# A change to a kernel

A Trainium2 kernel in raw Bass. Each change is traced through the code before it is run; then its result is given, and at the end why.

## The inputs

From the reference program:

~~~python
D_MODEL = 1024
BATCH = 1
SEQ = 512
DEPTH = 2
CHUNK = 64
Q_BLOCK = 128
NORM_EPS = 1e-6
ROPE_THETA = 500000.0
A_HEADS = 8
A_KV_HEADS = 2
A_HEAD_DIM = 64
IDX_HEADS = 4
IDX_DIM = 64
TOPK_MAX = 256
ROT_DIM = A_HEAD_DIM // 4
B_HEADS = 8
B_HEAD_DIM = 64
B_LEFT_CHUNKS = 8
B_MAX_REL = 128
C_HEADS = 4
C_HEAD_DIM = 128
C_CONV = 4
A_WIDTH = A_HEADS * A_HEAD_DIM
A_KV_WIDTH = A_KV_HEADS * A_HEAD_DIM
B_WIDTH = B_HEADS * B_HEAD_DIM
C_WIDTH = C_HEADS * C_HEAD_DIM
BRANCH_WIDTH = 512
N_BRANCH = 3
IN_SPLITS = (A_WIDTH, A_KV_WIDTH, A_KV_WIDTH, IDX_HEADS * IDX_DIM, IDX_DIM, IDX_HEADS, A_WIDTH,
             B_WIDTH, B_WIDTH, B_WIDTH, B_WIDTH,
             C_WIDTH, C_WIDTH, C_WIDTH, C_HEADS, C_HEADS, C_WIDTH, C_WIDTH,
             N_BRANCH * D_MODEL)
IN_WIDTH = sum(IN_SPLITS)
kernel_name = 'hybrid_dsa_chunkattn_mlstm_block'
_drawn_inputs = setup_inputs
def setup_inputs(seed: int = 0) -> dict:
    key = jax.random.key(seed)
    ks = jax.random.split(key, 13)
    f32 = jnp.float32
    x = jax.random.normal(ks[0], (BATCH, SEQ, D_MODEL), f32)
    norm_g = 1.0 + 0.01 * jax.random.normal(ks[1], (DEPTH, D_MODEL), f32)
    w_in = jax.random.normal(ks[2], (DEPTH, D_MODEL, IN_WIDTH), f32) * D_MODEL ** -0.5
    b_in = 0.01 * jax.random.normal(ks[3], (DEPTH, IN_WIDTH), f32)
    f_bias = jax.random.uniform(ks[4], (DEPTH, C_HEADS), f32, 3.0, 6.0)
    conv_w = jax.random.normal(ks[5], (DEPTH, C_CONV, 2 * C_WIDTH), f32) * C_CONV ** -0.5
    conv_b = 0.01 * jax.random.normal(ks[6], (DEPTH, 2 * C_WIDTH), f32)
    rel_bias = 0.1 * jax.random.normal(ks[7], (DEPTH, B_HEADS, 2 * B_MAX_REL + 1), f32)
    c_norm_w = 1.0 + 0.01 * jax.random.normal(ks[8], (DEPTH, C_WIDTH), f32)
    w_branch = jax.random.normal(ks[9], (DEPTH, N_BRANCH, BRANCH_WIDTH, D_MODEL), f32) * BRANCH_WIDTH ** -0.5
    w_out = jax.random.normal(ks[10], (DEPTH, D_MODEL, D_MODEL), f32) * D_MODEL ** -0.5
    final_g = 1.0 + 0.01 * jax.random.normal(ks[11], (D_MODEL,), f32)
    return {'x': x, 'norm_g': norm_g, 'w_in': w_in, 'b_in': b_in, 'f_bias': f_bias, 'conv_w': conv_w,
            'conv_b': conv_b, 'rel_bias': rel_bias, 'c_norm_w': c_norm_w, 'w_branch': w_branch,
            'w_out': w_out, 'final_g': final_g}
def setup_inputs(seed=0):
    import zlib
    import numpy as np
    out = dict(_drawn_inputs(seed))
    spreads = {}
    factors = {'norm_g': 4.762, 'conv_b': 8.0, 'rel_bias': 8.0, 'c_norm_w': 8.0, 'final_g': 5.656}
    for name, (base, spread) in spreads.items():
        noise = np.random.default_rng([zlib.crc32(name.encode()), seed]).standard_normal(out[name].shape)
        drawn = base * np.exp(spread * noise) if base else spread * noise
        out[name] = __import__('jax').numpy.asarray(drawn.astype(out[name].dtype))
    for name, factor in factors.items():
        out[name] = (out[name] * factor).astype(out[name].dtype)
    return out
~~~

## The kernel

This version passes the check below. Parts that the changes do not touch are left out, as marked.

~~~python
from contextlib import ExitStack
import concourse.bass as bass
from concourse import mybir
F32 = mybir.dt.float32
F32R = mybir.dt.float32r
BF16 = mybir.dt.bfloat16
ALU = mybir.AluOpType
ACT = mybir.ActivationFunctionType
P = 128
DEPTH, SEQ, D = 2, 512, 1024
NT = SEQ // P
DC = D // P
HEADS, HD = 8, 64
IDX_HEADS = 4
TOPK = 128
CH = 4
BR = 4
# ... lines 18 to 21 left out
U_IQ, U_IK, U_SMALL, U_AK, U_AV, U_AQ = 0, 2, 3, 4, 5, 6
U_BQ, U_BK, U_BV, U_CQ, U_CK, U_CV, U_AZ, U_BZ, U_CO, U_CZ = 10, 14, 18, 22, 26, 30, 34, 38, 42, 46
PROJ = 50
MIX = DC * 6
UNITS = PROJ + MIX + DC
U_OUT = PROJ + MIX
PASSES = 3 * DC
FREE = 1
SLOTS = 2
RAW = 4
RAW_USES = [(UNITS - s + RAW - 1) // RAW for s in range(RAW)]
C_GATE, C_NORM, C_CONVB, C_CONVW, C_CNORM, C_FBIAS, PCOLS = PROJ, 74, 82, 90, 122, 126, 128
K_ID, K_CHUNK, K_CAUSAL, K_COS, K_SIN, K_SEL, KCOLS = 0, 128, 256, 384, 896, 1408, 1920
ROUNDS = {5: 4, 6: 4, 7: 4, 8: 2, 9: 2, 10: 2, 11: 2, 12: 4, 13: 4, 14: 4, 15: 4, 16: 2}
def schedule():
    seq = []
# ... lines 38 to 44 left out
        for back, kind in ((1, "exp"), (2, "turn_p"), (3, "values")) if mlstm else ((3, "turn_p"), (2, "exp"), (4, "values")):
            if len(flying) >= back and flying[-back] is not None:
                seq.append((kind, flying[-back]))
    def flush():
        for _ in range(3):
            push(None)
        flying.clear()
    def units(a, b):
        seq.extend(("unit", u) for u in range(a, b))
    def index(t):
        for h in range(IDX_HEADS):
# ... lines 56 to 64 stand in the diff
    units(3, 5)
    seq.append(("turn_iw", 0))
    seq.append(("rope", U_AK))
    index(1)
    work = [("topk", (t, r, r + 1)) for t in (1, 2, 3) for r in range(TOPK // 8)]
    for u in range(5, 17):
# ... lines 71 to 83 left out
    first = 17
    n, late, rows = 0, [], -1
    for u in range(first, 38):
# ... lines 87 to 89 left out
        while n < upto:
            push(n)
            if work:
                if work[0][1][0] > 1 and work[0][1][1] == 0:
# ... lines 94 to 100 stand in the diff
            n += 1
            if k == 1:
                seq.extend(late)
                late = []
# ... lines 105 to 150 left out
    return interleave(seq)
CUT = ("cut", None)
def interleave(steps):
    seq, groups = [], [[]]
# ... lines 155 to 161 stand in the diff
                to = (2 * i + 1) * PASSES // (2 * len(groups))
                if to > at:
                    seq.append(("passes", (step[1], at, to)))
                    at = to
# ... lines 166 to 168 left out
            groups = [[]]
# ... lines 170 to 175 left out
    return {s: n for n, s in enumerate(steps)}, len(steps)
SCORE_USE, SCORE_USES = order("index", "scores")
SPARE_USE, SPARE_USES = order("turn_iw", "turn_v", "z_a", "z_b", "z_c", "turn_c", "out_gate")
SPARE_USES += 2
# ... lines 180 to 186 stand in the diff
    if n < 64:
        return "b", (n - 32) // NT, n % NT
    return "c", (n - 64) // NT, n % NT
def group(n):
# ... lines 191 to 197 stand in the diff
        def at(name, shape, dt, offset):
            return nc.alloc_sbuf_tensor_at(name, shape, dt, offset=offset)
        def region(size):
            a = cursor[0]
# ... lines 202 to 204 left out
        def sb(name, shape, dt=F32):
            size = mybir.dt.size(dt)
            for s in shape[1:]:
                size *= s
            return at(name, shape, dt, region(size))
        ROW = SEQ * 4
        xT = sb("xT", [P, DC, SEQ])
        h_hi = sb("h_hi", [P, DC, SEQ], F32R)
        h_lo = sb("h_lo", [P, DC, SEQ], F32R)
# ... lines 214 to 220 left out
        iq = at("iq", [P, 2, SEQ], F32, r1 + 6 * ROW)
# ... lines 222 to 224 left out
        r2 = region(24 * ROW + 64)
# ... lines 226 to 229 left out
        yb_lo = at("yb_lo", [P, BR, SEQ], F32R, r2 + 4 * ROW)
        r3 = r2 + 12 * ROW
        cv = at("cv", [P, NT, CH, P + 1], F32, r3)
        cq = at("cq", [P, CH, SEQ], F32, r3 + 4 * ROW + 64)
# ... lines 234 to 239 stand in the diff
        att["c"] = at("att_c", [P, NT, CH * P], F32, r4)
        merged_hi = at("merged_hi", [P, DC, SEQ], F32R, r4)
        stage = at("stage", [P, NT, D], F32, r4)
        MASK_AT = {1: 0, 2: 256, 3: 640}
# ... lines 244 to 251 left out
        consts = sb("consts", [P, KCOLS])
        ones = sb("ones", [P, SEQ])
        ident_b = sb("ident_b", [P, P], BF16)
        causal_b = sb("causal_b", [P, P], BF16)
        par_next = sb("par_next", [P, PCOLS])
# ... lines 257 to 263 stand in the diff
        norm = sb("norm", [P, SEQ])
        log1p = source = norm[0:CH, :]
        sel_r = sb("sel_r", [36, CH * P], F32R)
        decay_r = sb("decay_r", [36, 1280], F32R)
        pad = sb("pad", [P, 2, SEQ + 4])
# ... lines 269 to 281 left out
        tok = sb("tok", [P, NT])
# ... lines 283 to 285 left out
        ident = consts[:, K_ID:K_ID + P]
# ... lines 287 to 289 left out
        acc = [psum("acc0"), psum("acc1")]
        ps_s = [psum("ps_s0"), psum("ps_s1")]
        ps_t = [psum("ps_t0"), psum("ps_t1")]
        ps_o = psum("ps_o")
        spare = psum("spare")
# ... lines 295 to 301 stand in the diff
        const_ready, ones_ready, par_done = sem("const_ready"), sem("ones_ready"), sem("par_done")
        sq_ready, mean_ready, std_ready = sem("sq_ready"), sem("mean_ready"), sem("std_ready")
        hf_ready, h_hi_ready, h_even, h_odd = sem("hf_ready"), sem("h_hi_ready"), sem("h_even"), sem("h_odd")
        tok_ready, spread_ready = sem("tok_ready"), sem("spread_ready")
        spare_full, spare_free = sem("spare_full"), sem("spare_free")
        evac, roped, conv_sum, conv_tanh, conv_done = (
            sem("evac"), sem("roped"), sem("conv_sum"), sem("conv_tanh"), sem("conv_done"))
        small_ready, score_part = sem("small_ready"), sem("score_part")
        score_full, score_free = sem("score_full"), [sem("score_free0"), sem("score_free1")]
        max_ready, prob_ready = sem("max_ready"), sem("prob_ready")
        turn_full, turn_free = sem("turn_full"), [sem("turn_free0"), sem("turn_free1")]
        out_full, out_free = sem("out_full"), sem("out_free")
        z_ready, gated_ready, y_hi_ready, y_ready = sem("z_ready"), sem("gated_ready"), sem("y_hi_ready"), sem("y_ready")
        neg_abs, log_ready, rows_ready, rows_hi = sem("neg_abs"), sem("log_ready"), sem("rows_ready"), sem("rows_hi")
# ... lines 316 to 322 stand in the diff
        held = {"pe": sem("pe_held"), "dve": sem("dve_held"), "pool": sem("pool_held")}
        def hold(eng, name):
            eng.sem_inc(held[name], 1)
# ... lines 326 to 334 stand in the diff
            def full(n):
                return w_full[bass.ds(n, 1), :, :].rearrange("a p (k c) -> (a p) k c", c=P)
            with sp.Fori(0, DEPTH) as l:
                sp.wait_ge(par_done, l * 3 + FREE)
                sp.dma_start(par_next[:], params_in[bass.ds(l, 1), :, :].rearrange("a p c -> (a p) c")).then_inc(params_in_s, 16)
# ... lines 340 to 344 left out
                with sp.Fori(0, DC // 2) as i:
                    for b in range(12):
                        j, b6 = b // 6, b % 6
                        if b6 < 3:
                            src = full(l * 82 + i * 6 + (PROJ + j * 3 + b6))
                        else:
                            src = w_mix[bass.ds(l * 24 + i * 6 + (j * 3 + b6 - 3), 1), :, :].rearrange("a p (k c) -> (a p) k c", c=P)
# ... lines 352 to 355 left out
            for t in range(NT):
                sp.wait_ge(post_x, 2 * t + 2)
                sp.dma_start(out[t * P:(t + 1) * P, :], stage[:, t, :]).then_inc(out_s, 16)
            sp.wait_ge(out_s, 16 * NT)
        @block.gpsimd
        def _(pool):
            pool.memset(ones[:], 1.0).then_inc(ones_ready, 1)
            pool.memset(pad[:], 0.0).then_inc(ones_ready, 1)
            pool.memset(decay_r[:].bitcast(F32), 0.0).then_inc(ones_ready, 1)
            pool.sem_inc(split_full, RAW)
            for free in (*acc_free, spare_free, *score_free, *turn_free, out_free, mix_f, mix_ready, par_done):
                pool.sem_inc(free, FREE)
            def split(l, u, slot, raw, nk):
                pool.wait_ge(w_hi_done, l * UNITS + u + 1)
# ... lines 370 to 383 stand in the diff
                with pool.Fori(0, DC // RAW) as i:
                    for b in range(RAW):
# ... lines 386 to 394 stand in the diff
                    last = pe.transpose(ps_s[c % 2][:, t * P:(t + 1) * P], stage[:, t, c * P:(c + 1) * P], ident)
                last.then_inc(pre_t, 1)
            pe.wait_ge(pre_x, DC)
            pe.wait_ge(ones_ready, 3)
            pe.wait_ge(const_ready, 3)
            pe.transpose(spare[:, 0:P], ident, ident).then_inc(acc_full, SLOTS)
            def product(l, u, slot, uses, hi, lo, nk, first=0, to=PASSES, per_chunk=None):
                if first == 0:
                    pe.wait_ge(w_hi_done, l * UNITS + u + 1)
                    pe.wait_ge(acc_free[slot], l * (UNITS // 2) + uses + FREE)
                for i in range(first, min(to, 3 * nk)):
                    if i == 2 * nk:
                        pe.wait_ge(split_full, l * UNITS + u + (RAW + 1))
                    k = i // 2 if i < 2 * nk else i - 2 * nk
                    if per_chunk and i < 2 * nk and i % 2 == 0:
                        per_chunk(k)
                    w, x = (w_lo, hi) if i >= 2 * nk else (w_hi, lo if i % 2 else hi)
                    last = pe.matmul(acc[slot][:, :], w[:, slot, k, :], x[:, k, :], start=(i == 0), stop=(i == 3 * nk - 1))
                if to == PASSES:
                    last.then_inc(acc_full, 1)
# ... lines 415 to 424 stand in the diff
                use = SCORE_USE[step]
# ... lines 426 to 439 stand in the diff
                        hold(pe, "pe")
                        for t in range(NT):
                            last = pe.transpose(spare[:, t * IDX_HEADS:(t + 1) * IDX_HEADS],
                                                iw_row[:, t * P:(t + 1) * P], ident[0:IDX_HEADS, 0:IDX_HEADS])
                        last.then_inc(spare_full, 1)
                    elif kind == "turn_v":
                        use_spare(l, step)
                        pe.wait_ge(evac, evacs(l, n))
# ... lines 448 to 450 left out
                    elif kind == "index":
                        t, h = n
                        bank = scores_bank(l, step)
                        pe.wait_ge(roped, l * ROPES + ROPE[("rope", U_IK)] + 1)
                        b = h % 2 * HD
                        pe.matmul(bank[:, 0:(t + 1) * P], iq[b:b + HD, h // 2, t * P:(t + 1) * P],
                                  ik[b:b + HD, 0:(t + 1) * P], start=True, stop=True).then_inc(score_full, 1)
# ... lines 458 to 529 left out
                    elif kind == "out_gate":
                        use_spare(l, step)
                        pe.wait_ge(evac, evacs(l, U_CO + n))
# ... lines 533 to 535 left out
                with pe.Fori(0, DC) as j:
                    for b in range(3):
                        product(l, j * 6 + (PROJ + b), b % 2, j * 3 + (PROJ // 2 + b // 2), h_hi, h_lo, DC)
                    for b, (hi, lo) in enumerate(((ya_hi, ya_lo), (yb_hi, yb_lo), (yc_hi, yc_lo))):
                        pe.wait_ge(y_ready, l * 12 + 4 * b + 4)
                        product(l, j * 6 + (PROJ + 3 + b), (3 + b) % 2, j * 3 + (PROJ // 2 + (3 + b) // 2), hi, lo, BR)
                product(l, U_OUT, 0, U_OUT // 2, merged_hi, merged_lo, DC, per_chunk=
                        lambda k: pe.wait_ge(mix_ready, l * DC + (k + 1 + FREE)))
                product(l, U_OUT + 1, 1, U_OUT // 2, merged_hi, merged_lo, DC)
# ... lines 545 to 552 stand in the diff
                    pe.wait_ge(post_x, n - 1)
                t, half = n // 2, n % 2
                for c in range(4):
                    last = pe.transpose(ps_s[n % 2][:, c * P:(c + 1) * P], xT[:, half * 4 + c, t * P:(t + 1) * P], ident)
# ... lines 557 to 566 stand in the diff
            def high_part(l, first, b, nk=DC):
                raw, slot = b % RAW, b % SLOTS
                act.wait_ge(raw_full[raw], (l * RAW_USES[raw] + first // RAW + (b // RAW + 1)) * 16 if isinstance(first, int)
                            else (l * RAW_USES[raw] + first[1] + (b // RAW + 1)) * 16)
                at_u = first if isinstance(first, int) else first[0]
                act.wait_ge(acc_full, l * UNITS + at_u + (b + 1))
                act.activation(w_hi[:, slot, 0:nk, :], w_raw[:, raw, 0:nk, :], ACT.Copy).then_inc(w_hi_done, 1)
# ... lines 574 to 589 stand in the diff
                    act.wait_ge(acc_full, l * UNITS + n + (SLOTS + 1))
                    src, free = acc[n % 2][:, :], acc_free[n % 2]
                    bias, half = par[:, n:n + 1], par_half[:, n:n + 1]
                    if U_AZ <= n < U_CO or n >= U_CZ:
# ... lines 594 to 600 left out
                        act.activation(z_tile(zn, 1), src, ACT.Identity, bias=bias).then_inc(z_ready, 1)
                        act.wait_ge(z_ready, l * 12 + zn + 1)
                        act.sem_inc(free, 1)
                        act.sem_inc(evac, 1)
                        return
                    if U_CO <= n < U_CZ:
                        act.wait_ge(gated_ready, l * 12 + 8)
                        if n >= U_CO + 2:
                            act.wait_ge(og_used, l * CH + n - U_CO - 1)
                        act.activation((z_tanh, z)[n % 2][:, :], src, ACT.Tanh, bias=half, scale=0.5).then_inc(evac, 1)
                        act.wait_ge(evac, evacs(l, n))
                        act.sem_inc(free, 1)
# ... lines 613 to 620 stand in the diff
                    elif U_AQ <= n < U_BQ:
                        dst, scale, bias = aq[:, n - U_AQ, :], HD ** -0.5, par_eighth[:, n:n + 1]
                    elif U_BQ <= n < U_BK:
                        dst, scale, bias = bq[:, n - U_BQ, :], HD ** -0.5, par_eighth[:, n:n + 1]
                    elif U_BK <= n < U_BV:
                        dst = bk[:, n - U_BK, :]
                    else:
                        dst = pad[:, n % 2, 3:3 + SEQ]
                        if n == U_AV:
                            act.wait_ge(h_even, (l + 1) * (DC // 2))
                            act.wait_ge(h_odd, (l + 1) * (DC // 2))
                        elif U_CQ <= n - 2 < U_CV:
                            act.wait_ge(conv_sum, l * 8 + n - 2 - U_CQ + 1)
                        elif n - 2 >= U_BV:
                            act.wait_ge(spare_full, l * SPARE_USES + SPARE_USE[("turn_v", n - 2)] + 3)
                    act.activation(dst, src, ACT.Identity, bias=bias, scale=scale).then_inc(evac, 1)
                    act.wait_ge(evac, evacs(l, n))
                    act.sem_inc(free, 1)
                for kind, n in SEQUENCE:
                    step = (kind, n)
                    if kind == "unit":
# ... lines 642 to 647 stand in the diff
                            dst = av[:, :, :]
                        else:
                            dst = bv[:, :, (n - U_BV) * P:(n - U_BV + 1) * P] if n < U_CQ else cv[:, :, n - U_CV, 0:P]
                        act.activation(dst, spare[:, :].rearrange("p (t c) -> p t c", t=NT), ACT.Copy).then_inc(spare_free, 1)
                    elif kind == "conv_gate":
                        act.wait_ge(conv_sum, l * 8 + n + 1)
                        act.activation(z_tanh[:, :], turn[:, :], ACT.Tanh, scale=0.5).then_inc(conv_tanh, 1)
# ... lines 655 to 705 left out
                    elif kind == "turn_c":
                        act.wait_ge(rows_ready, l + 1)
                        act.activation(decay_r[0:CH, :], decay[:, :], ACT.Copy).then_inc(rows_hi, 1)
                        act.activation(run_max[:, :], run_max[:, :], ACT.Exp, scale=-1.0).then_inc(floor_ready, 1)
                    elif kind == "deviation":
                        act.wait_ge(var_ready, l + 1)
                        act.activation(dev[:, :, :], dev[:, :, :], ACT.Sqrt).then_inc(dev_ready, 1)
                act.wait_ge(y_ready, l * 12 + 12)
                with act.Fori(0, DC // 2) as i:
                    for j in range(2):
                        for b in range(3):
                            act.wait_ge(acc_full, l * UNITS + i * 12 + (PROJ + 6 * j + b + SLOTS + 1))
                            if b == 0:
                                act.wait_ge(mix_f, l * DC + i * 2 + (j + FREE))
                            act.activation(prob[:, b, :], acc[b % 2][:, :], ACT.Tanh,
                                           bias=par_half[:, bass.ds(i * 2 + (C_GATE + DC * b + j), 1)], scale=0.5).then_inc(gate_ready, 1)
                            act.wait_ge(gate_ready, l * 24 + i * 6 + (3 * j + b + 1))
                            act.sem_inc(acc_free[b % 2], 1)
                            high_part(l, (i * 12, i * 3), PROJ + 6 * j + b + 2, DC if b == 0 else BR)
                        high_part(l, (i * 12, i * 3), PROJ + 6 * j + 5, BR)
                        high_part(l, (i * 12, i * 3), PROJ + 6 * j + 6)
                        act.wait_ge(mix_f, l * DC + i * 2 + (j + 1 + FREE))
                        act.activation(merged_hi[:, bass.ds(i * 2 + j, 1), :], gated[:, :].rearrange("p (a n) -> p a n", a=1), ACT.Copy,
# ... lines 729 to 736 stand in the diff
                act.wait_ge(post_t, n + 1)
                act.activation(stage[:, n // 2, n % 2 * SEQ:(n % 2 + 1) * SEQ], ps_s[n % 2][:, :], ACT.Copy).then_inc(post_x, 1)
        @block.vector
        def _(dve):
            count = [0]
            def link(ins):
                count[0] += 1
                ins.then_inc(chain, 1)
# ... lines 745 to 752 stand in the diff
                    link(dve.tensor_tensor(turn[:, :], xT[:, c, :], xT[:, c, :], ALU.mult))
                    ins = dve.tensor_tensor(norm[:, :], norm[:, :], turn[:, :], ALU.add)
                    link(ins) if c < DC - 1 else ins.then_inc(sq_ready, 1)
            PRE = count[0]
            count[0] = 0
            def norms(n):
                dve.wait_ge(spare_full, n * SPARE_USES + 1)
                dve.tensor_scalar(tok[:, :], spare[:, 0:NT], 1.0 / D, EPS, ALU.mult, ALU.add).then_inc(mean_ready, 1)
                dve.wait_ge(std_ready, n + 1)
                dve.reciprocal(tok[:, :], tok[:, :]).then_inc(tok_ready, 1)
                dve.wait_ge(tok_ready, n + 1)
                dve.tensor_tensor(turn[:, :].rearrange("p (t q) -> p t q", t=NT), ident.unsqueeze(1).broadcast_to([P, NT, P]),
                                  tok[:, :].unsqueeze(2).broadcast_to([P, NT, P]), ALU.mult).then_inc(spread_ready, 1)
                dve.sem_inc(spare_free, 1)
# ... lines 767 to 789 stand in the diff
                        dve.tensor_scalar(i_row[:, :], src[32:32 + CH, :], par[32:32 + CH, n:n + 1], None, ALU.add)
                        dve.tensor_scalar(f_row[:, :], src[64:64 + CH, :], par[64:64 + CH, n:n + 1],
                                          par[64:64 + CH, C_FBIAS:C_FBIAS + 1], ALU.add, ALU.add)
                        link(dve.tensor_scalar(iw_row[:, :], src[0:IDX_HEADS, :], par[0:IDX_HEADS, n:n + 1],
                                               HD ** -0.5 * IDX_HEADS ** -0.5, ALU.add, ALU.mult))
                        dve.sem_inc(acc_free[n % 2], 1)
                        dve.sem_inc(small_ready, 1)
                    elif kind == "turn_iw":
                        dve.wait_ge(spare_full, l * SPARE_USES + SPARE_USE[step] + 3)
                        link(dve.tensor_copy(iw[:, :, :], spare[:, 0:NT * IDX_HEADS].rearrange("p (t h) -> p t h", t=NT)))
                        dve.sem_inc(spare_free, 1)
# ... lines 801 to 806 stand in the diff
                        link(dve.tensor_tensor(turn[:, :], turn[:, :], sin, ALU.mult))
                        link(dve.tensor_tensor(t, t, cos, ALU.mult))
                        dve.tensor_tensor(t, t, turn[:, :], ALU.add).then_inc(roped, 1)
                        dve.wait_ge(roped, l * ROPES + ROPE[step] + 1)
                    elif kind == "index":
# ... lines 812 to 814 left out
                        dve.wait_ge(score_free[use % 2], l * (SCORE_USES // 2) + use // 2 + 1 + FREE)
                        dst = score[:, t % 2, 0:w]
                        if h == 0:
                            dve.tensor_scalar(dst, prob[:, h % 2, 0:w], iw[:, t, h:h + 1], None, ALU.mult).then_inc(score_part, 1)
# ... lines 819 to 835 left out
                    elif kind == "conv":
                        dve.wait_ge(evac, evacs(l, U_CQ + n))
                        x = pad[:, n % 2, :]
                        for tap in (3, 2, 1, 0):
# ... lines 840 to 843 left out
                            else:
                                ins = dve.scalar_tensor_tensor(turn[:, :], x[:, tap:tap + SEQ], w, turn[:, :], ALU.mult, ALU.add)
                                link(ins) if tap else ins.then_inc(conv_sum, 1)
                    elif kind == "conv_gate":
                        dve.wait_ge(conv_tanh, l * 8 + n + 1)
                        dst = cq[:, n, :] if n < CH else ck[:, n - CH, :]
# ... lines 850 to 881 left out
                    elif kind == "values":
# ... lines 883 to 888 left out
                        if branch != "c":
                            o = n % 8 - 3
                            link(dve.reciprocal(row_inv[:, :], row_sum[:, o:o + 4]))
                            dst = (att["a"][:, t, (h - 3) * HD:(h + 1) * HD].rearrange("p (g d) -> p g d", g=4) if branch == "a"
# ... lines 893 to 956 left out
                    elif kind == "deviation":
                        dve.tensor_scalar(dev[:, :, :], moments[:, :, :, 1], 4.0 * EPS, None, ALU.add).then_inc(var_ready, 1)
# ... lines 959 to 967 left out
                with dve.Fori(0, DC) as j:
                    for b in range(3):
                        dve.wait_ge(acc_full, l * UNITS + j * 6 + (PROJ + 3 + b + SLOTS + 1))
                        dve.wait_ge(gate_ready, l * 24 + j * 3 + (b + 1))
                        if b == 0:
                            dve.wait_ge(mix_ready, l * DC + j + FREE)
# ... lines 974 to 976 left out
                        dve.sem_inc(acc_free[(3 + b) % 2], 1)
                        if b == 1:
                            dve.tensor_tensor(gated[:, :], gated[:, :], z[:, :], ALU.add).then_inc(chain_mix, 1)
                            dve.wait_ge(chain_mix, l * (4 * DC) + j * 4 + 3)
                    dve.tensor_tensor(gated[:, :], gated[:, :], z[:, :], ALU.add).then_inc(mix_f, 1)
                    dve.wait_ge(mix_hi, l * DC + j + 1)
# ... lines 983 to 1005 stand in the diff
    from concourse.bass_utils import run_bass_kernel_spmd
    a = {k: np.ascontiguousarray(v) for k, v in inputs.items()}
    f32 = a["x"].dtype
    w, b = a["w_in"], a["b_in"]
# ... lines 1010 to 1017 left out
    units = [cols(offs["iq"]), cols(offs["iq"] + P), np.concatenate([offs["ik"] + half] * 2), small, cols(offs["ak"]), cols(offs["av"])]
# ... lines 1019 to 1025 left out
    def unit(m, c):
# ... lines 1027 to 1029 left out
    w_full = np.stack([unit(w, c) for c in units + gate_units] + wo_units, axis=1).reshape(-1, P, D)
    wb = a["w_branch"]
    w_mix = np.stack([unit(wb[:, n], cols(j * P)) for j in range(DC) for n in range(3)], axis=1).reshape(-1, P, BR * P)
# ... lines 1033 to 1040 left out
    consts = np.zeros((P, KCOLS), f32)
# ... lines 1042 to 1047 left out
    for s in (0, 64):
        consts[s:s + 64, K_COS:K_COS + SEQ] = 1.0
        for r, sign in ((0, -1.0), (8, 1.0)):
            consts[s + r:s + r + 8, K_COS:K_COS + SEQ] = np.cos(ang)
            consts[s + r:s + r + 8, K_SIN:K_SIN + SEQ] = sign * np.sin(ang)
    for h in range(CH):
# ... lines 1054 to 1060 stand in the diff
    out = nc.dram_tensor("out", (SEQ, D), F32, kind="ExternalOutput").ap()
    build(nc, *args, out)
    got = run_bass_kernel_spmd(nc, [arrays], core_ids=[0])
    return got.results[0]["out"].reshape(1, SEQ, D)
~~~

## The check

Each version is built for the chip and then run in the instruction-level simulator with its race detector on. The run must end, and the outputs must be finite and agree with the reference within bounds. A version can fail by a data race, a semaphore race, a deadlock, NaN or inf, wrong values, a read of memory that it has not written, or a refusal by the build. The simulator fills memory that was never written with NaN and refuses most reads of bytes that still belong to an earlier tile.

## Change 1, to the kernel above

~~~diff
--- before.py
+++ after.py
@@ -56,9 +56,12 @@
             seq.extend((CUT, ("index", (t, h))))
     def topk(t, a=0, b=TOPK // 8):
         seq.append(("topk", (t, a, b)))
-    units(0, 1)
+    seq.extend((("passes", (0, 0, 2 * DC - 2)), ("norm_sum", 0), ("passes", (0, 2 * DC - 2, PASSES)), ("unit", 0)))
+    seq.extend((("passes", (1, 0, 2)), ("norm_spread", 0), ("passes", (1, 2, PASSES))))
+    seq.extend(("h", c) for c in range(6))
+    seq.append(("unit", 1))
+    seq.extend(("h", c) for c in range(6, DC))
     seq.append(("rope", 0))
-    units(1, 2)
     seq.append(("rope", 1))
     units(2, 3)
     seq.append(("rope", 2))
@@ -94,7 +97,6 @@
                     index(work[0][1][0])
                 seq.append(work.pop(0))
             if n == 31:
-                flush()
                 rows = 0
             if n >= 32 and n % NT == NT - 1 and (n - 32) // NT + 2 < HEADS:
                 seq.append(("rel_bias", (n - 32) // NT + 2))
@@ -155,7 +157,7 @@
     for step in steps:
         if step == CUT:
             groups.append([])
-        elif step[0] == "unit":
+        elif step[0] == "unit" and step[1] >= 2:
             groups = [g for g in groups if g]
             at = 0
             for i, g in enumerate(groups):
@@ -180,7 +182,7 @@
 ITEMS = 80
 GROUPS = 24
 ROPE, ROPES = order("rope")
-DVE_STEPS = 261
+DVE_STEPS = 265
 def item(n):
     if n < 32:
         return "a", n % HEADS, n // HEADS
@@ -191,7 +193,7 @@
     return (n // 4, n % 4, 4) if n < 64 else (n // 2 - 16, n % 2, 2)
 def evacs(l, n):
     return l * (PROJ - 1) + (n + 1 if n < U_SMALL else n)
-def build(nc, x_in, w_full, w_mix, params_in, rel_in, final_in, consts_in, out):
+def build(nc, x_in, w_full, w_mix, params_in, rel_in, gains_in, consts_in, out):
     ctx = ExitStack()
     with ctx:
         cursor = [(nc.sbuf_base + 63) // 64 * 64]
@@ -234,6 +236,8 @@
         ck = at("ck", [P, CH, SEQ], F32, r3 + 8 * ROW + 64)
         yc_hi = at("yc_hi", [P, BR, SEQ], F32R, r3 + 4 * ROW + 64)
         yc_lo = at("yc_lo", [P, BR, SEQ], F32R, r3 + 8 * ROW + 64)
+        xg_hi = at("xg_hi", [P, DC, SEQ], F32R, r2)
+        xg_lo = at("xg_lo", [P, DC, SEQ], F32R, r2 + 16 * ROW + 64)
         merged_lo = at("merged_lo", [P, DC, SEQ], F32R, r2 + 8 * ROW)
         r4 = region(8 * ROW)
         att = {"a": at("att_a", [P, NT, HEADS * HD], F32, r4), "b": at("att_b", [P, NT, HEADS * HD], F32, r4 + 4 * ROW)}
@@ -257,7 +261,7 @@
         par = sb("par", [P, PCOLS])
         par_half = sb("par_half", [P, PCOLS])
         par_eighth = sb("par_eighth", [P, PCOLS])
-        final_g = sb("final_g", [P, DC])
+        gains = sb("gains", [P, (DEPTH + 1) * DC])
         prob = sb("prob", [P, 3, SEQ])
         prob_t = sb("prob_t", [P, 2, SEQ])
         turn = sb("turn", [P, SEQ])
@@ -295,7 +299,8 @@
         def sem(name):
             return ctx.enter_context(nc.semaphore(name))
         consts_in_s, params_in_s, rel_in_s, x_in_s, out_s = (
-            sem("consts_loaded"), sem("params_loaded"), [sem("rel_loaded0"), sem("rel_loaded1")], sem("x_loaded"), sem("out_stored"))
+            [sem("ident_loaded"), sem("consts_loaded"), sem("gains_loaded")], sem("params_loaded"),
+            [sem("rel_loaded0"), sem("rel_loaded1")], [sem(f"x_loaded{c}") for c in range(0, DC, 2)], sem("out_stored"))
         raw_full = [sem(f"raw_full{s}") for s in range(RAW)]
         w_hi_done, split_full, acc_full = sem("w_hi_done"), sem("split_full"), sem("acc_full")
         acc_free = [sem("acc_free0"), sem("acc_free1")]
@@ -316,7 +321,7 @@
         decay_ready, floor_ready, ones_col = sem("decay_ready"), sem("floor_ready"), sem("ones_col")
         og_used, var_ready, dev_ready, normed = sem("og_used"), sem("var_ready"), sem("dev_ready"), sem("normed")
         gate_ready, mix_f, mix_hi, mix_ready = sem("gate_ready"), sem("mix_f"), sem("mix_hi"), sem("mix_ready")
-        x_step = sem("x_step")
+        x_step, xg_hi_done, xg_ready = sem("x_step"), sem("xg_hi_done"), sem("xg_ready")
         pre_t, pre_x = sem("pre_t"), sem("pre_x")
         post_f, post_t, post_x = sem("post_f"), sem("post_t"), sem("post_x")
         chain, chain_mix, chain_out = sem("chain"), sem("chain_mix"), sem("chain_out")
@@ -326,9 +331,12 @@
         block = ctx.enter_context(nc.Block())
         @block.sync
         def _(sp):
-            sp.dma_start(stage[:], x_in.rearrange("(t p) d -> p t d", p=P)).then_inc(x_in_s, 16)
-            sp.dma_start(consts[:], consts_in).then_inc(consts_in_s, 16)
-            sp.dma_start(final_g[:], final_in).then_inc(consts_in_s, 16)
+            sp.dma_start(ident, consts_in[:, K_ID:K_ID + P]).then_inc(consts_in_s[0], 16)
+            for c in range(0, DC, 2):
+                sp.dma_start(stage[:, :, c * P:(c + 2) * P], x_in[:, c * P:(c + 2) * P].rearrange("(t p) d -> p t d", p=P))\
+                    .then_inc(x_in_s[c // 2], 16)
+                if c == 0:
+                    sp.dma_start(gains[:], gains_in).then_inc(consts_in_s[2], 16)
             def load(l, u, slot, source, nk, back=RAW):
                 sp.wait_ge(split_full, l * UNITS + u + (RAW + 1 - back))
                 sp.dma_start(w_raw[:, slot, 0:nk, :], source).then_inc(raw_full[slot], 16)
@@ -370,14 +378,16 @@
                 pool.tensor_tensor(w_lo[:, slot, 0:nk, :], w_raw[:, raw, 0:nk, :], w_hi[:, slot, 0:nk, :].bitcast(F32),
                                    ALU.subtract).then_inc(split_full, 1)
             with pool.Fori(0, DEPTH) as l:
-                for u in range(2):
-                    split(l, u, u, u, DC)
+                for u in range(3):
+                    split(l, u, u % SLOTS, u, DC)
                 for c in range(1, DC, 2):
                     pool.wait_ge(h_hi_ready, l * DC + c + 1)
                     pool.tensor_tensor(h_lo[:, c, :], pad[:, 1, 3:3 + SEQ], h_hi[:, c, :].bitcast(F32), ALU.subtract).then_inc(h_odd, 1)
-                with pool.Fori(0, (PROJ - 2) // RAW) as i:
-                    for b in range(2, RAW + 2):
+                with pool.Fori(0, (PROJ - 3) // RAW) as i:
+                    for b in range(3, RAW + 3):
                         split(l, i * RAW + b, b % SLOTS, b % RAW, DC)
+                for u in range(3 + (PROJ - 3) // RAW * RAW, PROJ):
+                    split(l, u, u % SLOTS, u % RAW, DC)
                 with pool.Fori(0, DC // 2) as i:
                     for b in range(12):
                         split(l, i * 12 + (PROJ + b), b % SLOTS, (PROJ + b) % RAW, DC if b % 6 < 3 else BR)
@@ -386,9 +396,10 @@
                         split(l, i * RAW + (U_OUT + b), b % SLOTS, (U_OUT + b) % RAW, DC)
         @block.tensor
         def _(pe):
-            pe.wait_ge(consts_in_s, 32)
-            pe.wait_ge(x_in_s, 16)
+            pe.wait_ge(consts_in_s[0], 16)
             for c in range(DC):
+                if c % 2 == 0:
+                    pe.wait_ge(x_in_s[c // 2], 16)
                 if c >= 2:
                     pe.wait_ge(pre_x, c - 1)
                 for t in range(NT):
@@ -415,10 +426,12 @@
             def use_spare(l, step):
                 pe.wait_ge(spare_free, l * SPARE_USES + SPARE_USE[step] + 2 + FREE)
             def norm_sum(n):
+                pe.wait_ge(spare_free, n * SPARE_USES + FREE)
                 pe.wait_ge(sq_ready, n + 1)
                 for t in range(NT):
                     last = pe.matmul(spare[:, t:t + 1], norm[:, t * P:(t + 1) * P], ones[:, 0:1], start=True, stop=True)
                 last.then_inc(spare_full, 1)
+            def norm_spread(n):
                 pe.wait_ge(spread_ready, n + 1)
                 pe.matmul(spare[:, :], ones[:, 0:P], turn[:, :], start=True, stop=True).then_inc(spare_full, 1)
             def scores_bank(l, step):
@@ -426,14 +439,17 @@
                 pe.wait_ge(score_free[use % 2], l * (SCORE_USES // 2) + use // 2 + FREE)
                 return ps_s[use % 2]
             with pe.Fori(0, DEPTH) as l:
-                pe.wait_ge(spare_free, l * SPARE_USES + FREE)
-                norm_sum(l)
                 for kind, n in SEQUENCE:
                     step = (kind, n)
                     if kind == "passes":
                         n, first, to = n
-                        product(l, n, n % 2, n // 2, h_hi, h_lo, DC, first, to,
-                                (lambda k: pe.wait_ge((h_even, h_odd)[k % 2], l * (DC // 2) + k // 2 + 1)) if n == 0 else None)
+                        product(l, n, n % 2, n // 2, h_hi if n >= 2 else xg_hi, h_lo if n >= 2 else xg_lo, DC, first, to,
+                                (lambda k: pe.wait_ge(xg_ready, l * DC + k + 1)) if n == 0 else
+                                (lambda k: pe.wait_ge((h_even, h_odd)[k % 2], l * (DC // 2) + k // 2 + 1)) if n == 2 else None)
+                    elif kind == "norm_sum":
+                        norm_sum(l)
+                    elif kind == "norm_spread":
+                        norm_spread(l)
                     elif kind == "turn_iw":
                         use_spare(l, step)
                         pe.wait_ge(small_ready, l + 1)
@@ -545,8 +561,8 @@
                 with pe.Fori(1, DC // 2) as i:
                     for b in range(2):
                         product(l, i * 2 + (U_OUT + b), b, i + U_OUT // 2, merged_hi, merged_lo, DC)
-            pe.wait_ge(spare_free, DEPTH * SPARE_USES + FREE)
             norm_sum(DEPTH)
+            norm_spread(DEPTH)
             pe.wait_ge(post_f, DC)
             for n in range(2 * NT):
                 if n >= 2:
@@ -557,10 +573,14 @@
                 last.then_inc(post_t, 1)
         @block.scalar
         def _(act):
+            act.dma_start(consts[:, P:KCOLS], consts_in[:, P:KCOLS]).then_inc(consts_in_s[1], 16)
+            act.wait_ge(consts_in_s[2], 16)
             for c in range(DC):
                 act.wait_ge(pre_t, c + 1)
                 act.activation(xT[:, c, :], ps_s[c % 2][:, :], ACT.Copy).then_inc(pre_x, 1)
-            act.wait_ge(consts_in_s, 32)
+                act.wait_ge(pre_x, c + 1)
+                act.activation(xg_hi[:, c, :], xT[:, c, :], ACT.Copy, scale=gains[:, c:c + 1]).then_inc(xg_hi_done, 1)
+            act.wait_ge(consts_in_s[1], 16)
             act.activation(ident_b[:, :], ident, ACT.Copy).then_inc(const_ready, 1)
             act.activation(causal_b[:, :], consts[:, K_CAUSAL:K_CAUSAL + P], ACT.Copy).then_inc(const_ready, 1)
             act.activation(sel_r[:, :], consts[0:36, K_SEL:K_SEL + CH * P], ACT.Copy).then_inc(const_ready, 1)
@@ -574,16 +594,6 @@
             with act.Fori(0, DEPTH) as l:
                 high_part(l, 0, 0)
                 high_part(l, 0, 1)
-                act.wait_ge(params_in_s, l * 16 + 16)
-                act.wait_ge(mean_ready, l + 1)
-                act.activation(tok[:, :], tok[:, :], ACT.Sqrt).then_inc(std_ready, 1)
-                act.activation(par[:, :], par_next[:, :], ACT.Copy).then_inc(par_done, 1)
-                act.activation(par_half[:, :], par_next[:, :], ACT.Copy, scale=0.5).then_inc(par_done, 1)
-                act.activation(par_eighth[:, :], par_next[:, :], ACT.Copy, scale=HD ** -0.5).then_inc(par_done, 1)
-                for c in range(DC):
-                    act.wait_ge(hf_ready, l * DC + c + 1)
-                    act.activation(h_hi[:, c, :], pad[:, c % 2, 3:3 + SEQ], ACT.Copy).then_inc(h_hi_ready, 1)
-                act.wait_ge(par_done, l * 3 + 3 + FREE)
                 def z_tile(zn, which):
                     return ((z_tanh[:, :], z[:, :]) if zn < 8 or zn % 2 == 0 else (prob[:, 0, :], prob[:, 1, :]))[which]
                 def read_sums(n):
@@ -613,8 +623,11 @@
                         return
                     scale = 1.0
                     if n < U_IK:
-                        dst = iq[:, n, :]
-                    elif n == U_IK:
+                        act.activation(iq[:, n, :], src, ACT.Copy).then_inc(evac, 1)
+                        act.wait_ge(evac, evacs(l, n))
+                        act.sem_inc(free, 1)
+                        return
+                    if n == U_IK:
                         dst = ik[:, :]
                     elif n == U_AK:
                         dst = ak[:, :]
@@ -642,6 +655,17 @@
                         if n != U_SMALL:
                             read_sums(n)
                         high_part(l, 0, n + 2)
+                    elif kind == "norm_sum":
+                        act.wait_ge(params_in_s, l * 16 + 16)
+                        act.wait_ge(mean_ready, l + 1)
+                        act.activation(tok[:, :], tok[:, :], ACT.Sqrt).then_inc(std_ready, 1)
+                        act.activation(par[:, :], par_next[:, :], ACT.Copy).then_inc(par_done, 1)
+                        act.activation(par_half[:, :], par_next[:, :], ACT.Copy, scale=0.5).then_inc(par_done, 1)
+                        act.activation(par_eighth[:, :], par_next[:, :], ACT.Copy, scale=HD ** -0.5).then_inc(par_done, 1)
+                        act.wait_ge(par_done, l * 3 + 3 + FREE)
+                    elif kind == "h":
+                        act.wait_ge(hf_ready, l * DC + n + 1)
+                        act.activation(h_hi[:, n, :], pad[:, n % 2, 3:3 + SEQ], ACT.Copy).then_inc(h_hi_ready, 1)
                     elif kind == "turn_v":
                         act.wait_ge(spare_full, l * SPARE_USES + SPARE_USE[step] + 3)
                         if n == U_AV:
@@ -729,8 +753,12 @@
                                        scale=0.5).then_inc(mix_hi, 1)
                         high_part(l, (i * 12, i * 3), PROJ + 6 * j + 7)
                 act.activation(tok[:, 0:1], ones[:, 0:1], ACT.Sqrt)
-                for u in range(U_OUT + 2, UNITS):
-                    high_part(l, 0, u)
+                for c in range(DC):
+                    if c + 2 < DC:
+                        high_part(l, 0, U_OUT + 2 + c)
+                    act.wait_ge(x_step, l * DC + c + 1)
+                    act.activation(xg_hi[:, c, :], xT[:, c, :], ACT.Copy, scale=gains[:, bass.ds(l * DC + (DC + c), 1)])\
+                       .then_inc(xg_hi_done, 1)
             act.wait_ge(mean_ready, DEPTH + 1)
             act.activation(tok[:, :], tok[:, :], ACT.Sqrt).then_inc(std_ready, 1)
             for n in range(2 * NT):
@@ -745,8 +773,11 @@
                 dve.wait_ge(chain, base[0] + count[0])
             base = [0]
             dve.wait_ge(ones_ready, 3)
+            dve.wait_ge(consts_in_s[2], 16)
             for c in range(DC):
-                dve.wait_ge(pre_x, c + 1)
+                dve.wait_ge(xg_hi_done, c + 1)
+                dve.scalar_tensor_tensor(xg_lo[:, c, :], xT[:, c, :], gains[:, c:c + 1], xg_hi[:, c, :].bitcast(F32),
+                                         ALU.mult, ALU.subtract).then_inc(xg_ready, 1)
                 if c == 0:
                     link(dve.tensor_tensor(norm[:, :], xT[:, c, :], xT[:, c, :], ALU.mult))
                 else:
@@ -767,23 +798,22 @@
                 dve.wait_ge(spare_full, n * SPARE_USES + 2)
             with dve.Fori(0, DEPTH) as l:
                 base[0] = l * DVE_STEPS + PRE
-                norms(l)
-                dve.wait_ge(par_done, l * 3 + 1 + FREE)
                 def h_lo_part(c):
                     dve.wait_ge(h_hi_ready, l * DC + c + 1)
                     dve.tensor_tensor(h_lo[:, c, :], pad[:, 0, 3:3 + SEQ], h_hi[:, c, :].bitcast(F32), ALU.subtract).then_inc(h_even, 1)
-                for c in range(DC):
-                    if c >= 2:
-                        dve.wait_ge((h_even, h_odd)[c % 2], l * (DC // 2) + c // 2)
-                    dve.scalar_tensor_tensor(pad[:, c % 2, 3:3 + SEQ], xT[:, c, :], par[:, C_NORM + c:C_NORM + c + 1], spare[:, :],
-                                             ALU.mult, ALU.mult).then_inc(hf_ready, 1)
-                    if c % 2:
-                        h_lo_part(c - 1)
-                dve.wait_ge(hf_ready, l * DC + DC)
-                dve.sem_inc(spare_free, 1)
                 for kind, n in SEQUENCE:
                     step = (kind, n)
-                    if kind == "unit" and n == U_SMALL:
+                    if kind == "norm_sum":
+                        norms(l)
+                        dve.wait_ge(par_done, l * 3 + 1 + FREE)
+                    elif kind == "h":
+                        if n >= 2:
+                            dve.wait_ge((h_even, h_odd)[n % 2], l * (DC // 2) + n // 2)
+                        dve.scalar_tensor_tensor(pad[:, n % 2, 3:3 + SEQ], xT[:, n, :], par[:, C_NORM + n:C_NORM + n + 1], spare[:, :],
+                                                 ALU.mult, ALU.mult).then_inc(hf_ready, 1)
+                        if n % 2:
+                            h_lo_part(n - 1)
+                    elif kind == "unit" and n == U_SMALL:
                         dve.wait_ge(acc_full, l * UNITS + n + (SLOTS + 1))
                         src = acc[n % 2]
                         dve.wait_ge(par_done, l * 3 + 3 + FREE)
@@ -801,6 +831,12 @@
                     elif kind == "rope":
                         dve.wait_ge(evac, evacs(l, n))
                         t = (iq[:, n, :] if n < U_IK else ik[:, :] if n == U_IK else ak[:, :] if n == U_AK else aq[:, n - U_AQ, :])
+                        if n < U_IK:
+                            link(dve.tensor_tensor(t, t, spare[:, :], ALU.mult))
+                            link(dve.tensor_scalar(t, t, par[:, n:n + 1], None, ALU.add))
+                            if n == U_IK - 1:
+                                dve.wait_ge(hf_ready, l * DC + DC)
+                                dve.sem_inc(spare_free, 1)
                         swap = [i + 8 if i < 8 else i - 8 if i < 16 else i for i in range(32)]
                         hold(dve, "dve")
                         link(dve.stream_shuffle(turn[:, :], t, swap))
@@ -983,23 +1019,26 @@
                     dve.scalar_tensor_tensor(merged_lo[:, bass.ds(j, 1), :], gated[:, :].rearrange("p (a n) -> p a n", a=1), 0.5,
                                              merged_hi[:, bass.ds(j, 1), :].bitcast(F32), ALU.mult, ALU.subtract).then_inc(mix_ready, 1)
                 dve.memset(norm[:, :], 0.0).then_inc(chain_out, 1)
-                dve.wait_ge(chain_out, l * (3 * DC + 1) + 1)
+                dve.wait_ge(chain_out, l * (2 * DC + 1) + 1)
                 hold(dve, "dve")
                 with dve.Fori(0, DC // 2) as i:
                     for b in range(2):
                         xc = xT[:, bass.ds(i * 2 + b, 1), :]
                         dve.wait_ge(acc_full, l * UNITS + i * 2 + (U_OUT + b + SLOTS + 1))
-                        dve.tensor_tensor(xc, xc, acc[b][:, :].rearrange("p (a n) -> p a n", a=1), ALU.add).then_inc(chain_out, 1)
-                        dve.wait_ge(chain_out, l * (3 * DC + 1) + i * 6 + (3 * b + 2))
+                        dve.tensor_tensor(xc, xc, acc[b][:, :].rearrange("p (a n) -> p a n", a=1), ALU.add).then_inc(x_step, 1)
+                        dve.wait_ge(x_step, l * DC + i * 2 + (b + 1))
                         dve.sem_inc(acc_free[b], 1)
                         dve.tensor_tensor(turn[:, :].rearrange("p (a n) -> p a n", a=1), xc, xc, ALU.mult).then_inc(chain_out, 1)
-                        dve.wait_ge(chain_out, l * (3 * DC + 1) + i * 6 + (3 * b + 3))
+                        dve.wait_ge(chain_out, l * (2 * DC + 1) + i * 4 + (2 * b + 2))
                         dve.tensor_tensor(norm[:, :], norm[:, :], turn[:, :], ALU.add).then_inc(chain_out, 1)
-                        dve.wait_ge(chain_out, l * (3 * DC + 1) + i * 6 + (3 * b + 4))
+                        dve.wait_ge(chain_out, l * (2 * DC + 1) + i * 4 + (2 * b + 3))
+                        dve.wait_ge(xg_hi_done, l * DC + i * 2 + (DC + b + 1))
+                        dve.scalar_tensor_tensor(xg_lo[:, bass.ds(i * 2 + b, 1), :], xc, gains[:, bass.ds(l * DC + i * 2 + (DC + b), 1)],
+                                                 xg_hi[:, bass.ds(i * 2 + b, 1), :].bitcast(F32), ALU.mult, ALU.subtract).then_inc(xg_ready, 1)
                 dve.sem_inc(sq_ready, 1)
             norms(DEPTH)
             for c in range(DC):
-                dve.scalar_tensor_tensor(xT[:, c, :], xT[:, c, :], final_g[:, c:c + 1], spare[:, :], ALU.mult, ALU.mult).then_inc(post_f, 1)
+                dve.scalar_tensor_tensor(xT[:, c, :], xT[:, c, :], gains[:, DEPTH * DC + c:DEPTH * DC + c + 1], spare[:, :], ALU.mult, ALU.mult).then_inc(post_f, 1)
 def kernel(**inputs):
     import numpy as np
     import concourse.bacc as bacc
@@ -1054,7 +1093,7 @@
         for r in (0, 32):
             consts[r + h, K_SEL + h * P:K_SEL + (h + 1) * P] = 1.0
     arrays = {"x": a["x"].reshape(SEQ, D), "w_full": w_full, "w_mix": w_mix, "params": params, "rel": rel,
-              "final_g": a["final_g"].reshape(DC, P).T, "consts": consts}
+              "gains": np.concatenate([a["norm_g"].reshape(-1, P), a["final_g"].reshape(-1, P)]).T, "consts": consts}
     arrays = {k: np.ascontiguousarray(v) for k, v in arrays.items()}
     nc = bacc.Bacc("TRN2", target_bir_lowering=False, num_devices=1, dynamic_dma_scratch_size=1024)
     args = [nc.dram_tensor(k, v.shape, mybir.dt.from_np(v.dtype), kind="ExternalInput").ap() for k, v in arrays.items()]
~~~

### Trace

1. Hunks in order.
 - `schedule()`: explicit `passes`, `norm_sum`, `norm_spread`, `h` and units 0 and 1 replace `units(0, 1)` and `units(1, 2)`.
 - The `flush()` at n == 31 goes.
 - `interleave`: only units ≥ 2 take the unit branch.
 - `DVE_STEPS` goes from 261 to 265. The `final_in` argument becomes `gains_in`.
 - `xg_hi` at r2 and `xg_lo` at r2+16·ROW+64 are new. `gains` is [128, 24].
 - Load semaphores are split; `xg_hi_done` and `xg_ready` are new.
 - Sync: ident, four x pieces and gains are loaded separately.
 - Pool: three leading splits, then groups of RAW from 3, then a remainder.
 - PE: per-piece waits; norm halves split; units 0 and 1 read `xg_*`; unit 2 waits on `h_even`/`h_odd`.
 - ACT: loads the rest of consts, forms `xg_hi`, moves norm and h work into the sequence, and evacuates units 0 and 1 without bias.
 - DVE: forms `xg_lo`, scales and biases in `rope` for n < 2, renumbers `chain_out`, and counts the `xT` add on `x_step`.
 - Host: builds the gains array.

2. Does the new placement overlap live data? ROW is 2048 bytes, so an [P, 8, 512] fp32 tile is 8 ROW. `xg_hi` covers r2 to r2+8 ROW, `merged_lo` r2+8 to r2+16 ROW, `cv` ends at r2+16 ROW+64, and `xg_lo` runs from there to r2+24 ROW+64, the end of the region. `xg_lo` shares bytes with `cq`, `ck`, `yc_hi` and `yc_lo`. Its writes at a layer's end follow `dve.wait_ge(acc_full, ... U_OUT + b + SLOTS + 1)`. The Trainium skill (TensorE page) says matmuls complete in program order, so the mix products have finished reading the y tiles. `xg_hi` follows the same point through `x_step`. `stage` lies in r4, apart from both.

3. Counts. `chain_out` per layer: memset 1, then 2 per chunk, 17 in all. The waits for i = 0 are 2, 3, 4, 5; for i = 3 they are 14, 15, 16, 17; layer 1 starts at 17+1. These agree. `xg_hi_done`: 8 before the loop, then chunk 0 of layer 0 waits 9 and chunk 7 waits 16. `xg_ready`: layer 0 waits 1 to 8, layer 1 waits 9 to 16, matching the increments. `DVE_STEPS`: two ropes gain two `link` calls each, so +4 is right.

4. Pool: splits 0, 1, 2; (50−3)//4 = 11 groups give 3 to 46; the remainder is 47, 48, 49. The slot of i·4+b is b%2 and its raw is b%4, so the numbering holds. At the end of the layer ACT issues `high_part` for U_OUT+2 through U_OUT+7, six calls, each needing unit U_OUT+c, before `x_step` c+1, which needs that same unit. No cycle there.

5. Loads and operands. PE waits `consts_in_s[0]` and each `x_in_s[c // 2]` before its transposes. ACT and DVE wait `consts_in_s[2]` before reading `gains`. The gains array is 16+8 rows transposed to [128, 24], and the largest index is 1·8+8+7 = 23. ACT reads the cos/sin half of `consts` only after `consts_in_s[1]`, and DVE's rope follows `evac`. A [128,1] pointer as scale is an operand the ScalarE page allows. DVE's rope multiply takes `iq` from SBUF and `spare` from PSUM: one PSUM tensor, which is legal.

6. Algebra of units 0 and 1: W·(x·g), times the token factor in `spare`, plus bias `par[:, n:n + 1]`, equals the former result. `spare` is released once, at rope 1, after the waits that cover the h reads, so the total per layer stays the same.

7. Now the PE order. What does `interleave` do with the hand-written head? Its input begins: passes (0,0,14), norm_sum, passes (0,14,24), unit 0, passes (1,0,2), norm_spread, passes (1,2,24), h 0..5, unit 1, h 6..7, rope 0, rope 1, unit 2. Units 0 and 1 no longer match `elif step[0] == "unit" and step[1] >= 2`. No CUT occurs among them. The branch for other steps is in the left-out lines 170 to 175; steps have to be collected in `groups`, since `groups.append([])` and `enumerate(groups)` have no other content to handle. So all of the head sits in groups[0] when unit 2 arrives.

8. For unit 2, len(groups) = 1 and `at = 0`. At i = 0, `to = (2 * i + 1) * PASSES // (2 * len(groups))` = 24//2 = 12. As 12 > 0, `seq.append(("passes", (step[1], at, to)))` emits passes (2, 0, 12). The printed loop places this append before any line that could emit g (166 on). The emitted sequence therefore starts with passes (2, 0, 12), ahead of passes (0, 0, 14). In the earlier code unit 0 met an empty group list and unit 1 only the group [rope 0], so no product could be placed before an earlier unit.

9. Can PE survive that order? With l = 0, `product(l, 2, 0, 1, ...)` and first = 0 runs `pe.wait_ge(w_hi_done, l * UNITS + u + 1)`, that is ≥ 3. ACT has issued `high_part(l, 0, 0)` and `high_part(l, 0, 1)`, giving 2. The third comes from `high_part(l, 0, n + 2)` in step unit 0, behind `norm_sum` on ACT, which waits `mean_ready` ≥ 1. That comes from DVE `norms`, which waits `spare_full` ≥ 1, which only PE's `norm_sum` increments, and that is queued behind the blocked wait. Even past it, `acc_free[0]` ≥ 1+FREE = 2 needs unit 0 evacuated, and chunk 0 needs `h_even` ≥ 1, which needs `norm_spread`. The cycle is closed: PE on ACT, ACT on DVE, DVE on PE.

10. Could a left-out line rescue it? Only if the other-step branch put these steps straight into `seq`; then CUT groups would be empty for every unit, and the interleaving would serve nothing. That is unlikely, though it is not printed.

11. The removed `flush()`: items 31 and 32 share the same pipeline depth, and item 31's values step comes with push 34. Whether row work precedes it depends on left-out lines. It would be met later in any case.

12. Weighing: space, counters, loads and algebra hold. The one finding is the passes of unit 2 issued before those of units 0 and 1, a wait cycle in layer 0 on every schedule. The forecast is a hang right after the preamble; the remaining doubt is the unseen branch of `interleave`.

Verdict before the run: it deadlocks (chance of passing: 24 in 100).

### Result

The version deadlocked.

~~~text
DeadlockException: Deadlock detected!
simulate(): machine quiescent with 11 timeline(s) still parked — deadlock:
  Core 0: PE waits for ACT, ACT waits for DVE, DVE waits for PE.
  The program has branches, so an instruction said to be still to come may never run.
  Core 0: PE is stuck at I-9616 (FusedRegOps, just before kernel.py:423): w_hi_done (Sem115) is 2 and must be >= 3. ACT I-4542 (Activation, kernel.py:593) adds 1 on each pass of its loop, and ACT is stuck in that loop at I-4556; 69 more instructions would add to it.
  Core 0: ACT is stuck at I-4556 (Activation, kernel.py:661): mean_ready (Sem124) is 0 and must be >= 1. DVE I-6673 (TensorScalarPtr, kernel.py:791) would add 1, but DVE is stuck at it; 1 more instruction would add to it.
  Core 0: DVE is stuck at I-6673 (TensorScalarPtr, kernel.py:791): spare_full (Sem132) is 0 and must be >= 1. PE I-891 (Matmult, kernel.py:432) would add 1, but comes 44 instructions after I-9616, wh
~~~

## Trying a fix

Steps 8 and 9 found it. PE's `w_hi_done` 2 against 3 is unit 2's product, emitted first; ACT's `mean_ready` 0 and DVE's `spare_full` 0 close the cycle through `norm_sum`. The message breaks off in its DVE line. The written head must enter `seq` in order.

~~~diff
--- before.py
+++ after.py
@@ -158,5 +158,7 @@
         if step == CUT:
             groups.append([])
-        elif step[0] == "unit" and step[1] >= 2:
+        elif step[0] in ("passes", "norm_sum", "norm_spread", "h") or step[0] == "unit" and step[1] < 2:
+            seq.append(step)
+        elif step[0] == "unit":
             groups = [g for g in groups if g]
             at = 0
~~~

The head now reaches `seq` as written, so `norm_sum`, `norm_spread` and units 0 and 1 precede unit 2's passes. Only ropes 0 and 1 stay in the group for unit 2. They do nothing on PE, and DVE runs every `h` before them. No count or space changes. The risk is a fault that the deadlock hid: the removed `flush()` at item 31, or region neighbours in left-out lines. Chance of passing: 69 in 100.

The patched version passed the check.

The run confirms the cause: with the head appended straight to `seq`, the check passes. The patch cures the fault. It gives up no printed part of the change, and unit 2's passes can still be split around ropes 0 and 1. The risk named for the removed `flush()`, which rested on left-out lines, did not show in the simulator; the patched version was not run on a chip.

## Why change 1 failed

Each engine runs its own instruction stream in program order, so a product emitted first blocks every PE step behind it, including those that its own wait needs. This comes from the code; the Trainium skill's architecture page gives each engine its own stream. Before the change, PE ran `norm_sum(l)` ahead of the loop over `SEQUENCE`, and units 0 and 1 each took the unit branch. A chip would wait for ever on the same semaphores (not run).

The trace in hindsight. The forecast was right, and steps 8 and 9 decided it: their order of passes and their ring of waits recount correctly. Step 9 says too much in "which only PE's `norm_sum` increments": `norm_spread` and `turn_iw` on PE also add to `spare_full`, but they too stand behind the blocked product, so the ring holds. Step 5 is false in "ACT reads the cos/sin half of `consts`": in the printed lines ACT reads the `K_CAUSAL` and `K_SEL` columns there. The wait on `consts_in_s[1]` still covers those reads.

Steps 7 and 10 rested on the left-out branch of `interleave`; the deadlock settles that it collects the head. Step 11's "comes with push 34" rests on left-out lines. The patched version also lacks that `flush()` and passes, so in the simulator its removal is no fault.

To carry over. When a generator that interleaves steps gets a new hand-ordered prefix and a narrowed trigger condition, write out the sequence it emits at the first trigger, and compare each engine's waits, in order, with what its peers can have issued by then.
